# Transformer trunk: softmax attention, two chunked mixers, gated feed-forward network

A Trainium2 kernel in Tile, and a series of changes to it. Each change is traced through the code, then its result is given.

The kernel norms and projects the tokens in two halves, splits operands into high and low float32r parts, and stores the projections in DRAM scratch tiles. `merge` and the loop over `chain` interleave Python generators, so the code order of projection, mixer and attention work is set by counts of `yield`. In `attention`, `att_prep` loads a head's `QA`, `KA`, `QB`, `KB` and `V` and writes the row maxima into row 66 of `QB`; `att_scores` then forms exponentials, and `att_values` follows `SKEW` steps later. Heads alternate between two sets of single-slot pools, and every mixer writes its quarter of the columns of `s_y`. Tile derives the waits between conflicting accesses from their order in the code; `phase_out` reads `s_y`, and `ffn_half` finishes each half from its results.

## The inputs

The reference program's inputs, by name, type and shape:

~~~text
x: float32 [1, 2048, 1024]
lb_logits: float32 [1, 256]
norm_mix_g: float32 [1, 1024]
w_in: float32 [1, 1024, 3600]
b_in: float32 [1, 3600]
a_q_g: float32 [1, 64]
a_k_g: float32 [1, 64]
b_conv_w: float32 [1, 4, 512]
out_g: float32 [1, 1024]
w_out: float32 [1, 1024, 1024]
norm_ffn_g: float32 [1, 1024]
w_up: float32 [1, 1024, 5632]
ffn_conv_w: float32 [1, 3, 5632]
ffn_conv_b: float32 [1, 5632]
w_down: float32 [1, 2816, 1024]
~~~

## The kernel

This version passes the check below. Parts that the changes do not touch are left out, as marked.

~~~python
from contextlib import ExitStack
from itertools import chain
import numpy as np
import concourse.bass as bass
import concourse.tile as tile
from concourse import mybir
from concourse._compat import with_exitstack
F32 = mybir.dt.float32
F32R = mybir.dt.float32r
BF16 = mybir.dt.bfloat16
U8 = mybir.dt.uint8
I32 = mybir.dt.int32
AF = mybir.ActivationFunctionType
ALU = mybir.AluOpType
AX = mybir.AxisListType
PSUM = bass.MemoryType.PSUM
DRAM = bass.MemoryType.DRAM
P = 128
T = 2048
D = 1024
DT = D // P
HD = 64
AH = 8
BH = 4
CH = 4
DFF = 2816
NP = DFF // P
BLK = 512
NBLK = T // BLK
HALF = 1024
EPS = 1e-6
NEG = -1e30
SB, PVB, PFB, SKEW, VB = 2, 1, 4, 2, 2
RZ, RA = 1.5, 2
LEAD0, LEAD = 6, 20
PHM, PLM = 3, 5
HM, HP, HZ = 0, 0, 0
ORDER = (
    "bv bo ci cg b0 b1 c0 c1 k0 k1 q0 q1 v0 v1",
    "k0 k1 q0 q1 v0 v1 ci cg bo bv b0 b1 c0 c1",
)
OFF_AQ, OFF_AK, OFF_AV, OFF_AF = 0, 512, 1024, 1536
OFF_BQK, OFF_BV, OFF_BI, OFF_BF, OFF_BO = 1544, 2056, 2312, 2316, 2320
OFF_CQ, OFF_CF, OFF_CI, OFF_CG = 2576, 2832, 3088, 3344
def shape_consts():
    i = np.arange(P)
    ident = np.eye(P, dtype=np.float32)
    mnat = np.where(i[None, :] > i[:, None], np.float32(NEG), np.float32(0)).astype(np.float32)
    mtr = np.where(i[None, :] < i[:, None], np.float32(NEG), np.float32(0)).astype(np.float32)
    s, t = i[:, None], i[None, :]
    masks = []
    h = 1
    while h < P:
        m = (s // (2 * h) == t // (2 * h)) & ((s // h) % 2 == 0)
        masks.append(m[:, (i // h) % 2 == 1])
        h *= 2
# ... lines 57 to 59 left out
    for h in range(BH):
        selm[BH + h, h, :] = 1.0
        sel2[h, h // 2, (h % 2) * HD : (h % 2 + 1) * HD] = 1.0
    return {
        "ident": ident,
        "mnat": mnat,
# ... lines 66 to 70 left out
class K:
    def __init__(self, ctx, tc, a, out):
        self.ctx, self.tc, self.nc, self.a, self.out = ctx, tc, tc.nc, a, out
        self.n = 0
    def nm(self, s):
        self.n += 1
        return f"{s}_{self.n}"
    def t(self, pool, shape, dt=F32, tag=None, bufs=None):
        kw = {} if bufs is None else {"bufs": bufs}
        return pool.tile(list(shape), dt, tag=tag, name=self.nm(tag), **kw)
def rms_scale(k, pool, out, ss, n, epsf, tag):
# ... lines 82 to 95 left out
def norm_to_T(k, pool, psum, ptag, x, gb, hi, lo, tok, xn=None):
# ... lines 97 to 107 left out
    for q in range(2):
# ... lines 109 to 114 left out
        nc.vector.tensor_tensor(lo[:, 4 * q : 4 * q + 4, tok : tok + P], ps, h.bitcast(F32), op=ALU.subtract)
def load_split(k, wp, src, tag="w", n=2):
    nc = k.nc
    width = src.shape[1]
    hi = k.t(wp, [P, DT, width], F32R, tag=tag + "hi")
    lo = k.t(wp, [P, DT, width], F32R, tag=tag + "lo")
    for q in range(0, DT, n):
        raw = k.t(wp, [P, n, width], tag=tag + "raw")
        nc.sync.dma_start(raw, src[q * P : (q + n) * P, :].rearrange("(dt p) c -> p dt c", p=P))
        h = hi[:, q : q + n, :]
        nc.scalar.activation(h, raw, AF.Copy)
        nc.gpsimd.tensor_tensor(lo[:, q : q + n, :], raw, h.bitcast(F32), op=ALU.subtract)
    return hi, lo
def mm3(nc, out, lhs, rhs, n, lsl, rsl):
    for i in range(n):
        for j, (a, b) in enumerate(((0, 0), (0, 1), (1, 0))):
            nc.tensor.matmul(out, lsl(lhs[a], i), rsl(rhs[b], i), start=(i == 0 and j == 0), stop=(i == n - 1 and j == 2))
def z_norm(k, hf, pz, wp, psum, spare=()):
    hts = []
    for b in range(2):
        hi = k.t(pz, [P, DT, BLK], F32R, tag="hhi")
        lo = k.t(pz, [P, DT, BLK], F32R, tag="hlo")
        for tt in range(4):
            t0 = hf * HALF + b * BLK + tt * P
            xp, tag, bufs = ((wp, "wraw", 2), *spare)[(4 * b + tt) % (1 + len(spare))]
            x = k.t(xp, [P, D], tag=tag, bufs=bufs)
            k.nc.sync.dma_start(x, k.a["x"][0, t0 : t0 + P, :])
            norm_to_T(k, pz, psum, "t", x, k.gmix, hi, lo, tt * P, xn=x)
        hts.append((hi, lo))
    return hts
def z_groups(k, hf, hts, pz, wp, psum):
    nc = k.nc
    w_in, b_in = k.a["w_in"][0], k.a["b_in"][0]
    def nat_mm(ps, w, b, tt):
        mm3(nc, ps, hts[b], w, DT, lambda x, i: x[:, i, tt * P : (tt + 1) * P], lambda x, i: x[:, i, :])
    def ct_group(off, dst, r0, c):
        w = load_split(k, wp, w_in[:, off : off + 256], n=4)
        for b in range(2):
            for ct in range(2):
                ps = k.t(psum, [P, BLK], tag="w")
                mm3(nc, ps, w, hts[b], DT, lambda x, i: x[:, i, ct * P : (ct + 1) * P], lambda x, i: x[:, i, :])
                st = k.t(pz, [P, BLK], tag="z", bufs=3)
                nc.scalar.activation(st, ps, AF.Identity, bias=k.col[:, c + ct : c + ct + 1])
                t0 = hf * HALF + b * BLK
                nc.sync.dma_start(dst[r0 + ct * P : r0 + (ct + 1) * P, t0 : t0 + BLK], st)
                yield ct == 1
    def nat_group(off, kind, g):
        gated = len(kind) == 2
        width = 264 if gated else 256
        w = load_split(k, wp, w_in[:, off : off + width], n=4)
        bias = k.t(pz, [P, width], tag="bias")
        nc.sync.dma_start(bias, b_in[off : off + width].unsqueeze(0).broadcast_to([P, width]))
        for b in range(2):
            if gated:
                pg = k.t(pz, [P, 4, 36], tag="pg")
                nc.gpsimd.memset(pg, 0.0)
            for tp in range(2):
                t0 = hf * HALF + b * BLK + tp * 2 * P
                z = k.t(pz, [P, 2, 256], tag="z", bufs=3)
                if gated:
                    for i in range(2):
                        ps = k.t(psum, [P, width], tag="w")
                        nat_mm(ps, w, b, 2 * tp + i)
                        nc.vector.tensor_tensor(z[:, i, :], ps[:, 0:256], bias[:, 0:256], op=ALU.add)
                        pgi = pg[:, 2 * tp + i, :]
                        if kind == "va":
                            nc.vector.tensor_tensor(pgi[:, 0:8], ps[:, 256:264], bias[:, 256:264], op=ALU.add)
                        else:
                            nc.vector.tensor_tensor(
                                pgi.rearrange("p (a c) -> p a c", c=4)[:, 0:9:8, :],
                                ps[:, 256:264].rearrange("p (a c) -> p a c", c=4),
                                bias[:, 256:264].rearrange("p (a c) -> p a c", c=4),
                                op=ALU.add,
                            )
                        if i == 0:
                            yield False
                else:
                    ps = k.t(psum, [P, 2, 256], tag="w")
                    for i in range(2):
                        nat_mm(ps[:, i, :], w, b, 2 * tp + i)
                    nc.vector.tensor_tensor(z, ps, bias.unsqueeze(1).broadcast_to([P, 2, 256]), op=ALU.add)
                if kind[0] == "n":
                    nc.sync.dma_start(
                        k.s_n[t0 : t0 + 2 * P, g * 256 : (g + 1) * 256].rearrange("(tt p) c -> p tt c", p=P), z
                    )
                elif kind[0] == "v":
                    z4 = z.rearrange("p tt (h d) -> p tt h d", d=HD)
                    for tt in range(2):
                        v = k.t(pz, [P, 4, 130], F32R, tag="h", bufs=3)
                        nc.gpsimd.memset(v[:, :, 64:65].bitcast(F32), 1.0)
                        nc.gpsimd.memset(v[:, :, 129:130].bitcast(F32), 0.0)
                        nc.scalar.activation(v[:, :, 0:64], z4[:, tt], AF.Copy)
                        nc.gpsimd.tensor_tensor(
                            v[:, :, 65:129], z4[:, tt], v[:, :, 0:64].bitcast(F32), op=ALU.subtract
                        )
                        nc.sync.dma_start(
                            k.s_v[t0 + tt * P : t0 + (tt + 1) * P, 4 * g : 4 * g + 4, :], v.bitcast(F32)
                        )
                else:
                    qk_norm_T(k, pz, psum, z, kind, g, t0)
                if gated and tp == 1:
                    pr = k.t(psum, [36, BLK], tag="w")
                    for tt in range(4):
                        nc.tensor.transpose(pr[:, tt * P : (tt + 1) * P], pg[:, tt, :], k.ident)
                    (gates_a if kind == "va" else gates_b)(k, pz, pr, hf * 2 + b)
                yield tp == 1
    groups = {
        "bv": nat_group(OFF_BV, "nb", 0),
        "bo": nat_group(OFF_BO, "n", 1),
        "ci": nat_group(OFF_CI, "n", 2),
        "cg": nat_group(OFF_CG, "n", 3),
        "b0": ct_group(OFF_BQK, k.s_bqk, 0, 0),
        "b1": ct_group(OFF_BQK + 256, k.s_bqk, 256, 2),
        "c0": ct_group(OFF_CQ, k.s_c, 0, 4),
        "c1": ct_group(OFF_CQ + 256, k.s_c, 256, 6),
        "k0": nat_group(OFF_AK, "k", 0),
        "k1": nat_group(OFF_AK + 256, "k", 1),
        "q0": nat_group(OFF_AQ, "q", 0),
        "q1": nat_group(OFF_AQ + 256, "q", 1),
        "v0": nat_group(OFF_AV, "v", 0),
        "v1": nat_group(OFF_AV + 256, "va", 1),
    }
    order = ORDER[hf].split()
    order = order[:2] * 2 + [g for g in order[2:-2] for _ in range(2)] + order[-2:] * 2
    for i in order:
        for end in groups[i]:
            yield
            if end:
                break
def qk_norm_T(k, pz, psum, z, kind, g, t0):
    nc = k.nc
    hi = k.t(pz, [P, 2, 2 * P], F32R, tag="h", bufs=3)
    sq = hi.bitcast(F32).rearrange("p c (a d) -> p (c a) d", d=HD)
    z8 = z.rearrange("p tt (h d) -> p (tt h) d", d=HD)
    nc.scalar.activation(sq, z8, AF.Square)
    ss = k.t(pz, [P, 8], tag="ss")
    nc.vector.tensor_reduce(ss, sq, axis=AX.X, op=ALU.add)
    rstd = k.t(pz, [P, 8], tag="rstd")
    rms_scale(k, pz, rstd, ss, HD, 1.0, "h")
    nc.gpsimd.tensor_tensor(z8, z8, rstd.unsqueeze(2).broadcast_to([P, 8, HD]), op=ALU.mult)
    gcol = k.gq if kind == "q" else k.gk
    dhi, dlo = (k.s_qh, k.s_ql) if kind == "q" else (k.s_kh, k.s_kl)
    ps = k.t(psum, [P, 2, 2 * P], tag="t", bufs=2)
    for c in range(2):
        for tt in range(2):
            nc.tensor.transpose(
                ps[:, c, tt * P : (tt + 1) * P],
                z[:, tt, c * P : (c + 1) * P],
                k.ident,
            )
    lo = k.t(pz, [P, 2, 2 * P], F32R, tag="l", bufs=2)
    nc.scalar.activation(hi, ps, AF.Copy, scale=gcol)
    nc.vector.scalar_tensor_tensor(lo, ps, gcol, hi.bitcast(F32), op0=ALU.mult, op1=ALU.subtract)
    for dst, src in ((dhi, hi), (dlo, lo)):
        nc.sync.dma_start(
            dst[g * 256 : (g + 1) * 256, t0 : t0 + 2 * P].rearrange("(c p) t -> p c t", p=P), src.bitcast(F32)
        )
def log_sigmoid(k, lf, z):
    nc = k.nc
    n = z.shape[0]
    nc.vector.scalar_tensor_tensor(lf, z, -1.0, z, op0=ALU.mult, op1=ALU.max)
    nc.scalar.activation(lf, lf, AF.Tanh, scale=0.5)
    nc.scalar.activation(lf, lf, AF.Ln, scale=0.5, bias=k.half[0:n])
    nc.vector.scalar_tensor_tensor(lf, z, 0.0, lf, op0=ALU.min, op1=ALU.add)
def gates_a(k, pz, pr, blk):
    nc = k.nc
    A = slice(0, AH)
    def g(n, dt=F32):
        return k.t(pz, [P, BLK], dt, tag=f"g{n}", bufs=1)
    z, lf, cs, fc, fl = g(0), g(1), g(2), g(3, F32R), g(4, F32R)
    nc.scalar.activation(z[A], pr[A], AF.Copy)
    log_sigmoid(k, lf[A], z[A])
    nc.vector.tensor_tensor_scan(cs[A], k.scan1[A], lf[A], k.carry[A, 0:1], op0=ALU.mult, op1=ALU.add)
# ... lines 288 to 293 left out
def gates_b(k, pz, pr, blk):
    nc = k.nc
    G, F = slice(0, 4), slice(32, 36)
    def g(n, dt=F32):
        return k.t(pz, [P, BLK], dt, tag=f"g{n}", bufs=1)
    def ch4(x):
        return x.rearrange("p (c l) -> p c l", l=P)
# ... lines 301 to 333 left out
def phase_b(k, blk, pb, psum):
# ... lines 335 to 451 left out
    finish_heads(k, pb, num, r, gate, 1.0, t0, 512)
def finish_heads(k, pb, num, r, gate, epsf, t0, col):
    nc = k.nc
    sq = k.t(pb, [P, 16, HD], tag="p4", bufs=2)
    nc.scalar.activation(sq, num, AF.Square)
    ss = k.t(pb, [P, 16], tag="f_ss")
    nc.vector.tensor_reduce(ss, sq, axis=AX.X, op=ALU.add)
    if r is not None:
        nc.vector.tensor_tensor(ss, ss, r, op=ALU.mult)
        nc.vector.tensor_tensor(ss, ss, r, op=ALU.mult)
    s = k.t(pb, [P, 16], tag="f_s")
    rms_scale(k, pb, s, ss, HD, epsf, "f")
    if r is not None:
        nc.vector.tensor_tensor(s, s, r, op=ALU.mult)
    nc.vector.tensor_tensor(sq, num, s.unsqueeze(2).broadcast_to([P, 16, HD]), op=ALU.mult)
    nc.gpsimd.tensor_tensor(sq, sq, gate.rearrange("p c (h d) -> p (c h) d", d=HD), op=ALU.mult)
    nc.sync.dma_start(
        k.s_y[t0 // BLK][:, col : col + 256].rearrange("(tt p) c -> p tt c", p=P),
        sq.rearrange("p (c h) d -> p c (h d)", h=4),
    )
def phase_c(k, blk, pb, psum):
# ... lines 473 to 477 left out
    for j in range(2):
# ... lines 479 to 495 left out
        def diagonal():
            for i in range(2):
                r = slice(i * HD, (i + 1) * HD)
                ps = k.t(psum, [P, 4, P], tag="b")
                for c in range(4):
                    cs = slice(c * P, (c + 1) * P)
                    nc.tensor.matmul(ps[:, c, :], kk[r, cs], q[r, cs], start=True, stop=True)
                nc.vector.tensor_tensor(att[i], ps, k.ident.unsqueeze(1).broadcast_to([P, 4, P]), op=ALU.mult)
        def level(lv):
            h = 1 << lv
            def second(x):
                return x.rearrange("p (n two h) -> p n two h", two=2, h=h)[:, :, 1, :]
# ... lines 508 to 524 left out
        while h < P:
            level(lv)
            yield
            nb = BLK // (2 * h)
            t2 = tot.rearrange("p (n two) -> p n two", two=2)
            q3 = q.rearrange("p (n two h) -> p n two h", two=2, h=h)
            k3 = kk.rearrange("p (n two h) -> p n two h", two=2, h=h)
            nc.vector.tensor_tensor(
                q3[:, :, 1, :], q3[:, :, 1, :], t2[:, :, 0:1].broadcast_to([P, nb, h]), op=ALU.mult
            )
            nc.vector.tensor_tensor(
                k3[:, :, 0, :], k3[:, :, 0, :], t2[:, :, 1:2].broadcast_to([P, nb, h]), op=ALU.mult
            )
            nt = k.t(pb, [P, nb], tag=f"c_t{1 + lv % 2}")
            nc.vector.tensor_tensor(nt, t2[:, :, 0], t2[:, :, 1], op=ALU.mult)
            tot = nt
            h *= 2
            lv += 1
        for c in range(4):
            yield
            cs = slice(c * P, (c + 1) * P)
            po = [k.t(psum, [P, HD], tag="b") for _ in range(2)]
            for i in range(2):
                vh = v[:, c, (2 * j + i) * HD : (2 * j + i + 1) * HD]
                nc.tensor.matmul(po[i], att[i][:, c, :], vh, start=True, stop=False)
            for i in range(2):
                r = slice(i * HD, (i + 1) * HD)
                nc.tensor.matmul(po[i], q[r, cs], k.cstate[r, j, :], start=False, stop=True)
            for i in range(2):
                nc.scalar.activation(oc[:, c, j, i], po[i], AF.Copy)
# ... lines 555 to 558 left out
            pu = k.t(psum, [P, P], tag="b")
            nc.tensor.matmul(pu, kn, v[:, c, j * P : (j + 1) * P], start=True, stop=True)
            for i in range(2):
                r = slice(i * HD, (i + 1) * HD)
                nc.vector.scalar_tensor_tensor(
                    k.cstate[r, j, :],
                    k.cstate[r, j, :],
                    tot[r, c : c + 1],
                    pu[r, i * HD : (i + 1) * HD],
                    op0=ALU.mult,
                    op1=ALU.add,
                )
    gate = k.t(pb, [P, 4, 256], tag="p4", bufs=2)
    for c in range(0, 4, 2):
        gz = k.t(pb, [P, 2, 256], tag="ld", bufs=2)
        gc = gate[:, c : c + 2, :]
        nc.sync.dma_start(gz, k.s_n[t0 + c * P : t0 + (c + 2) * P, 768:1024].rearrange("(tt p) c -> p tt c", p=P))
        nc.scalar.activation(gc, gz, AF.Tanh, scale=0.5)
        nc.vector.scalar_tensor_tensor(gc, gc, 1.0, gz, op0=ALU.add, op1=ALU.mult)
    nc.gpsimd.tensor_tensor(gate, gate, k.gbc[:, 256:512].unsqueeze(1).broadcast_to([P, 4, 256]), op=ALU.mult)
    finish_heads(k, pb, oc.rearrange("p c j i d -> p (c j i) d"), None, gate, 4.0, t0, 768)
def qb_order(h):
    return (2, 3, 0, 1) if h == AH - 1 else (0, 1, 2, 3)
def att_prep(k, h, pa, psum, st):
    nc = k.nc
    r = slice(h * HD, (h + 1) * HD)
    QA, KA, QB, KB = (k.t(k.pat[f"{t[1]}{h % 2}"], [P, T], F32R, tag=t) for t in ("QA", "KA", "QB", "KB"))
    V = k.t(k.pat[f"V{h % 2}"], [P, 16, 130], F32R, tag="V")
    st.update(QA=QA, KA=KA, QB=QB, KB=KB, V=V, h=h, o=None)
    def ld(dst, src):
        nc.sync.dma_start(dst.bitcast(F32), src)
    ld(QB[0:64], k.s_qh[r])
    ld(KB[0:64], k.s_kh[r])
    ld(QB[64:66], k.s_one[0:2])
    ld(KB[64:66], k.s_fc[h])
    ld(KB[66:67], k.s_one[2:3])
    ld(QA[0:64], k.s_qh[r])
    ld(QA[64:128], k.s_ql[r])
    ld(KA[0:64], k.s_kl[r])
    ld(KA[64:128], k.s_kh[r])
    ld(V, k.s_v[:, h, :].rearrange("(jt p) c -> p jt c", p=P))
    for qb in qb_order(h):
        mx = k.t(pa, [P, 4, 4], tag="mx")
        if qb < 3:
            nc.vector.memset(mx, NEG)
        for i in range(4):
            q0 = qb * BLK + i * P
            for kb in range(qb + 1):
                last = kb == qb
                n = P * (i + 1) if last else BLK
                nn = max(n, 256)
                ps = k.t(psum, [P, BLK], tag="m", bufs=2)
                nc.tensor.matmul(
                    ps[:, 0:nn], QB[0:66, q0 : q0 + P], KB[0:66, kb * BLK : kb * BLK + nn], start=True, stop=not last
                )
                if last:
                    nc.tensor.matmul(ps[:, n - P : n], k.identb, k.mnat, start=False, stop=True)
                nc.vector.tensor_reduce(mx[:, i, kb : kb + 1], ps[:, 0:n], axis=AX.X, op=ALU.max)
                if i < 3 or not last:
                    yield
        m4 = k.t(pa, [P, 4], tag="m4")
        nc.vector.tensor_reduce(m4, mx, axis=AX.X, op=ALU.max)
        pm = k.t(psum, [4, P], tag="m", bufs=2)
        nc.tensor.transpose(pm, m4, k.ident)
        mr = k.t(pa, [4, P], F32R, tag="mr")
        nc.vector.tensor_copy(mr, pm)
        nc.sync.dma_start(
            QB[66:67, qb * BLK : (qb + 1) * BLK].bitcast(F32).rearrange("o (i q) -> o i q", q=P), mr.bitcast(F32)
        )
        yield
def att_scores(k, st, pa, psum, qb, j):
    nc = k.nc
    QA, KA, QB, KB = (st[x] for x in ("QA", "KA", "QB", "KB"))
    js = slice(j * P, (j + 1) * P)
    d = max(j - 4 * qb, 0)
    c0 = min(d * P, 256)
    q0 = d * P
    qs = slice(qb * BLK + c0, (qb + 1) * BLK)
    ps = k.t(psum, [P, BLK], tag="s", bufs=SB)
    nc.tensor.matmul(ps[:, c0:], KB[0:67, js], QB[0:67, qs], start=True, stop=False)
    nc.tensor.matmul(ps[:, c0:], KA[:, js], QA[:, qs], start=False, stop=j < 4 * qb)
    if j >= 4 * qb:
        nc.tensor.matmul(ps[:, q0 : q0 + P], k.identb, k.mtr, start=False, stop=d < 3)
        if d == 3:
            nc.tensor.matmul(ps[:, c0:q0], k.identb, k.allneg, start=False, stop=True)
    pf = k.t(pa, [P, BLK], tag="pf", bufs=PFB)
    nc.scalar.activation(pf[:, c0:], ps[:, c0:], AF.Exp)
    ph = k.t(pa, [P, BLK], F32R, tag="ph", bufs=PFB)
    if j % PHM == PHM - 1:
        nc.vector.tensor_copy(ph[:, c0:], pf[:, c0:])
    else:
        nc.scalar.activation(ph[:, c0:], pf[:, c0:], AF.Copy)
    pl = k.t(pa, [P, BLK], F32R, tag="pl", bufs=PFB)
    eng = nc.vector if j % PLM == PLM - 1 else nc.gpsimd
    eng.tensor_tensor(pl[:, c0:], pf[:, c0:], ph[:, c0:].bitcast(F32), op=ALU.subtract)
    return c0, ph, pl
def att_values(k, st, pa, psum, qb, j, c0, ph, pl):
    nc = k.nc
    V = st["V"]
    if j == 0:
        st["po"] = k.t(psum, [65, BLK], tag="pv", bufs=PVB)
        if st["o"] is None:
            st["o"] = k.t(k.pat[f"o{st['h'] % 2}"], [P, 16, 65], tag="ao")
    po, o = st["po"], st["o"]
    nj = 4 * qb + 4
    nc.tensor.matmul(po[:, c0:], V[:, j, 0:65], ph[:, c0:], start=j == 0, stop=False)
    nc.tensor.matmul(po[0:64, c0:], V[:, j, 65:129], ph[:, c0:], start=False, stop=False)
    nc.tensor.matmul(po[:, c0:], V[:, j, 0:65], pl[:, c0:], start=False, stop=j == nj - 1)
    if j < nj - 1:
        return
    oT = k.t(k.pat["oT"], [65, BLK], tag="oT")
    nc.scalar.activation(oT, po, AF.Copy)
    pt = k.t(psum, [P, 4, 65], tag="m", bufs=2)
    for tt in range(4):
        nc.tensor.transpose(pt[:, tt, :], oT[:, tt * P : (tt + 1) * P], k.ident[0:65, 0:65])
    nc.vector.tensor_copy(o[:, 4 * qb : 4 * qb + 4, :], pt)
    if st["h"] == AH - 1:
        att_finish(k, st["h"], pa, o, 4 * qb, 4)
    elif qb == 3:
        att_finish(k, st["h"], pa, o, 0, 16)
def att_finish(k, h, pa, o, t0, n):
    nc = k.nc
    o = o[:, t0 : t0 + n, :]
    r = slice(h * HD, (h + 1) * HD)
    num = o[:, :, 0:64]
    rl = k.t(pa, [P, n], tag="rl")
    nc.vector.reciprocal(rl, o[:, :, 64])
    sq = k.t(pa, [P, n, HD], tag="asq", bufs=1)
    nc.scalar.activation(sq, num, AF.Square)
    ss = k.t(pa, [P, n], tag="ass")
    nc.vector.tensor_reduce(ss, sq, axis=AX.X, op=ALU.add)
    nc.vector.tensor_tensor(ss, ss, rl, op=ALU.mult)
    nc.vector.tensor_tensor(ss, ss, rl, op=ALU.mult)
    s = k.t(pa, [P, n], tag="as")
    rms_scale(k, pa, s, ss, HD, 1.0, "a")
    nc.vector.tensor_tensor(s, s, rl, op=ALU.mult)
    nc.vector.tensor_tensor(sq, num, s.unsqueeze(2).broadcast_to([P, n, HD]), op=ALU.mult)
    nc.gpsimd.tensor_tensor(sq, sq, k.ga[:, r].unsqueeze(1).broadcast_to([P, n, HD]), op=ALU.mult)
    for i in range(0, n, 4):
        nc.sync.dma_start(
            k.s_y[(t0 + i) // 4][:, h * HD : (h + 1) * HD].rearrange("(tt p) d -> p tt d", p=P), sq[:, i : i + 4, :]
        )
def attention(k, pa, psum):
    sts = [{} for _ in range(AH)]
    def preps():
        for h in range(AH):
            yield from att_prep(k, h, pa, psum, sts[h])
    prep = ahead(k.tc, preps(), HP)
    for _ in range(LEAD0):
        next(prep)
        yield
    lead, pend = LEAD0, []
    for h, st in enumerate(sts):
        for qb in qb_order(h):
            for j in range(4 * qb + 4):
                pend.append((st, pa, psum, qb, j, *att_scores(k, st, pa, psum, qb, j)))
                if len(pend) > SKEW:
                    att_values(k, *pend.pop(0))
                for _ in range(2 if lead < LEAD else 1):
                    next(prep, None)
                    lead += 1
                lead -= 1
                yield
    for x in pend:
        att_values(k, *x)
    yield
def w_out_load(k, pw):
    nc = k.nc
    whi = k.t(pw, [P, DT, D], F32R, tag="wohi")
    wlo = k.t(pw, [P, DT, D], F32R, tag="wolo")
    for ct in range(DT):
        raw = k.t(pw, [P, D], tag="woraw")
        nc.sync.dma_start(raw, k.a["w_out"][0, ct * P : (ct + 1) * P, :])
        nc.scalar.activation(whi[:, ct, :], raw, AF.Copy)
        nc.gpsimd.tensor_tensor(wlo[:, ct, :], raw, whi[:, ct, :].bitcast(F32), op=ALU.subtract)
    return whi, wlo
def phase_out(k, w, py, psy, po, psum):
    nc, a = k.nc, k.a
    order = list(range(8, 16)) + list(range(8))
    def load(i):
        y = k.t(py, [P, D], tag="yin")
# ... lines 740 to 743 left out
        for q in range(2):
            ps = k.t((psy, psum)[q], [P, 4, P], tag="ty", bufs=1)
            for j in range(4):
                ct = 4 * q + j
                nc.tensor.transpose(ps[:, j, :], y[:, ct * P : (ct + 1) * P], k.ident)
            qs = slice(4 * q, 4 * q + 4)
            nc.scalar.activation(yh[:, qs, :], ps, AF.Copy)
            nc.vector.tensor_tensor(yl[:, qs, :], ps, yh[:, qs, :].bitcast(F32), op=ALU.subtract)
        return yh, yl
    def norm(i):
        j = i % 8
        norm_to_T(k, po, psum, "tn", k.x2[j], k.gffn, k.h2hi, k.h2lo, j * P)
        if i >= 8:
            ts = slice(j * P, (j + 1) * P)
            nc.sync.dma_start(k.s_x2[ts, :], k.x2[j])
            nc.sync.dma_start(k.s_hh[:, :, ts], k.h2hi[:, :, ts].bitcast(F32))
            nc.sync.dma_start(k.s_hl[:, :, ts], k.h2lo[:, :, ts].bitcast(F32))
    y = load(order[0])
    for n, i in enumerate(order):
        ynext = load(order[n + 1]) if n + 1 < len(order) else None
        x2 = k.x2[i % 8]
        for m in range(2):
# ... lines 766 to 773 left out
def ffn_half(k, hf, wp, gp, psum):
    nc, a = k.nc, k.a
    w_up, w_down = a["w_up"][0], a["w_down"][0]
    GRP = 2
    def up_tile(ct):
        w = load_split(k, wp, w_up[:, ct * P : (ct + 1) * P], tag="u", n=4)
        ps = k.t(psum, [P, HALF], tag="u")
# ... lines 781 to 787 left out
        def cw(j):
            return k.fcol[:, j, ct : ct + 1]
# ... lines 790 to 792 left out
        nc.vector.scalar_tensor_tensor(u[:, 2:], ps[:, :-2], cw(0), u[:, 2:], op0=ALU.mult, op1=ALU.add)
        if hf == 0:
            nc.scalar.activation(k.halo[:, ct, :], ps[:, HALF - 2 :], AF.Copy)
        else:
            ha = k.halo[:, ct, :]
            nc.vector.scalar_tensor_tensor(u[:, 0:2], ha, cw(0), u[:, 0:2], op0=ALU.mult, op1=ALU.add)
            nc.vector.scalar_tensor_tensor(u[:, 0:1], ha[:, 1:2], cw(1), u[:, 0:1], op0=ALU.mult, op1=ALU.add)
        return u
    def pair(p):
        ug = up_tile(p)
# ... lines 803 to 808 left out
        nc.gpsimd.tensor_tensor(gl, uu, gh.bitcast(F32), op=ALU.subtract)
        raw = k.t(wp, [P, D], tag="draw", bufs=1)
        nc.sync.dma_start(raw, w_down[p * P : (p + 1) * P, :])
        dh = k.t(wp, [P, D], F32R, tag="dh")
        dl = k.t(wp, [P, D], F32R, tag="dl")
        nc.scalar.activation(dh, raw, AF.Copy)
        nc.vector.tensor_tensor(dl, raw, dh.bitcast(F32), op=ALU.subtract)
        return gh, gl, dh, dl
    def down(group, last):
        for i in range(8):
            ts = slice(i * P, (i + 1) * P)
            ps = k.t(psum, [P, D], tag="d")
            for m, (gh, gl, dh, dl) in enumerate(group):
                for j, (x, y) in enumerate(((gh, dh), (gh, dl), (gl, dh))):
                    for n in range(2):
                        ns = slice(n * BLK, (n + 1) * BLK)
                        nc.tensor.matmul(
                            ps[:, ns], x[:, ts], y[:, ns], start=(m == 0 and j == 0), stop=(m == len(group) - 1 and j == 2)
                        )
            nc.vector.tensor_tensor(k.x2[i], k.x2[i], ps, op=ALU.add)
            if last:
                t0 = hf * HALF + i * P
                nc.sync.dma_start(k.out[0, t0 : t0 + P, :], k.x2[i])
    pend, group = None, []
    for p in range(NP):
        group.append(pair(p))
        if pend is not None:
            down(pend, False)
            pend = None
        if len(group) == GRP:
            pend, group = group, []
    down(pend, True)
def tile_trunk(tc, a, out, stop=None):
    with ExitStack() as ctx:
        _trunk(ctx, tc, a, out, stop)
def ahead(tc, steps, offset):
    while True:
        with tc.high_priority(offset) if offset else ExitStack():
            if next(steps, steps) is steps:
                return
        yield
def merge(main, side, rate):
    due = 0.0
    for _ in main:
        due += rate
        while due >= 1.0:
            due -= 1.0
            if next(side, side) is side:
                break
def _trunk(ctx, tc, a, out, stop):
    nc = tc.nc
    k = K(ctx, tc, a, out)
    def pool(stack, name, bufs, **kw):
        if kw.get("space") is not DRAM:
            kw["reuse_waits"] = "tile"
        return stack.enter_context(tc.tile_pool(name=name, bufs=bufs, **kw))
    dp = pool(ctx, "scratch", 1, space=DRAM)
    for name, shape in (
# ... lines 867 to 869 left out
        ("s_kl", [512, T]),
        ("s_v", [T, AH, 130]),
        ("s_fc", [AH, 2, T]),
        ("s_bqk", [512, T]),
        ("s_c", [512, T]),
        ("s_n", [T, 1024]),
        ("s_rows", [NBLK, P, BLK]),
# ... lines 877 to 880 left out
    ):
        setattr(k, name, dp.tile(shape, F32, tag=name, name=name))
    k.s_y = [dp.tile([BLK, 1024], F32, tag=f"s_y{b}", name=f"s_y{b}") for b in range(NBLK)]
    cp = pool(ctx, "const", 1)
    k.ident = cp.tile([P, P], F32, tag="ident", name="ident")
    nc.sync.dma_start(k.ident, a["ident"])
    k.halo = cp.tile([P, 2 * NP, 2], F32, tag="halo", name="halo")
    k.fcol = cp.tile([P, 4, 2 * NP], F32, tag="fcol", name="fcol")
    with ExitStack() as mix:
        cm = pool(mix, "cmix", 1)
        def mconst(name, shape, dt=F32, src=None):
            t = cm.tile(list(shape), dt, tag=name, name=name)
            if src is not None:
                nc.gpsimd.dma_start(t, src)
            return t
        bc = ExitStack()
        pb = pool(bc, "bc", 1, side="right")
        psb = pool(bc, "psb", 3, space=PSUM, side="right")
        with ExitStack() as zs:
            pz = pool(zs, "z", 2)
            wp = pool(zs, "w", 2)
            psw = pool(zs, "psw", 3, space=PSUM)
            k.gmix = pz.tile([P, D], F32, tag="gmix", name="gmix", bufs=1)
            nc.sync.dma_start(k.gmix, a["norm_mix_g"][0:1, :].broadcast_to([P, D]))
            hts = z_norm(k, 0, pz, wp, psw, ((pb, "v", VB), (pb, "p4", 2)))
            consts(k, a, cp, mconst, pz, psw, cm)
            for _ in z_groups(k, 0, hts, pz, wp, psw):
                pass
            hts = z_norm(k, 1, pz, wp, psw)
            mix01 = ahead(tc, mixers(k, (0, 1), pb, psb), HZ)
            merge(z_groups(k, 1, hts, pz, wp, psw), mix01, RZ)
        with ExitStack() as at:
            k.pat = {n: pool(at, "at_" + n, 1) for n in ("ga", "oT", "B0", "B1", "A0", "A1")}
            pa = pool(at, "att", 2)
            k.pat.update((n, pool(at, "at_" + n, 1)) for n in ("V1", "o1", "o0", "V0"))
            psa = pool(at, "psa", SB, space=PSUM)
            k.ga = k.pat["ga"].tile([P, 512], F32, tag="ga", name="ga", bufs=1)
            nc.sync.dma_start(k.ga, a["out_g"][0:1, 0:512].broadcast_to([P, 512]))
            att = attention(k, pa, psa)
            for _ in chain(mix01, ahead(tc, mixers(k, (2, 3), pb, psb), HM)):
                for _ in range(RA):
                    next(att, None)
            bc.close()
            wo = ExitStack()
            w = w_out_load(k, pool(wo, "wo", 1, side="right"))
            for _ in att:
                pass
    py = pool(wo, "y", 2, side="right")
    psy = pool(wo, "psy", 1, space=PSUM, side="right")
    fx = pool(ctx, "ffnx", 1)
    k.gffn = fx.tile([P, D], F32, tag="gffn", name="gffn")
    nc.sync.dma_start(k.gffn, a["norm_ffn_g"][0:1, :].broadcast_to([P, D]))
    k.x2 = [fx.tile([P, D], F32, tag=f"x2_{i}", name=f"x2_{i}") for i in range(8)]
    k.h2hi = fx.tile([P, DT, HALF], F32R, tag="h2hi", name="h2hi")
    k.h2lo = fx.tile([P, DT, HALF], F32R, tag="h2lo", name="h2lo")
    with ExitStack() as os_:
        po = pool(os_, "po", 2)
        pso = pool(os_, "pso", 2, space=PSUM)
        phase_out(k, w, py, psy, po, pso)
    wo.close()
    with ExitStack() as fs:
        wp = pool(fs, "fw", 3)
        gp = pool(fs, "fg", 3)
        psf = pool(fs, "psf", 2, space=PSUM)
        for hf in range(2):
            if hf == 1:
                for dt in range(DT):
                    nc.sync.dma_start(k.h2hi[:, dt, :].bitcast(F32), k.s_hh[:, dt, :])
                    nc.sync.dma_start(k.h2lo[:, dt, :].bitcast(F32), k.s_hl[:, dt, :])
                for i in range(8):
                    nc.sync.dma_start(k.x2[i], k.s_x2[i * P : (i + 1) * P, :])
            ffn_half(k, hf, wp, gp, psf)
def mixers(k, blks, pb, psum):
    for b in blks:
        yield from phase_b(k, b, pb, psum)
        yield from phase_c(k, b, pb, psum)
def consts(k, a, cp, mconst, pz, psum, cm):
    nc = k.nc
    def cast(dst, src):
        raw = cm.tile([P, P], F32, tag="craw", name=k.nm("craw"))[:, 0 : src.shape[1]]
        nc.gpsimd.dma_start(raw, src)
        nc.vector.tensor_copy(dst, raw)
    k.identb = mconst("identb", [P, P], BF16)
    k.mnat = mconst("mnat", [P, P], BF16)
# ... lines 965 to 995 left out
    def row(r, src):
        nc.gpsimd.dma_start(pk[r : r + src.shape[0] // P, :], src.rearrange("(c p) -> c p", p=P))
# ... lines 998 to 1030 left out
_INS = [
# ... lines 1032 to 1034 left out
def kernel(**inputs):
# ... lines 1036 to 1041 left out
    for n, v in src.items():
        arrays[f"in_{n}_dram"] = v
        a[n] = nc.dram_tensor(f"in_{n}_dram", v.shape, mybir.dt.from_np(v.dtype), kind="ExternalInput").ap()
    out = nc.dram_tensor("out_0_dram", (1, T, D), F32, kind="ExternalOutput").ap()
# ... lines 1046 to 1050 left out
~~~

## The check

Each version is built for the chip and then run in the instruction-level simulator with its race detector on. The run must end, and the outputs must be finite and agree with the reference within bounds. A version can fail by a data race (a PSUM bank conflict among them), a semaphore race, a deadlock, NaN or inf, wrong values, a read of memory that it has not written, or a refusal by the build. The simulator fills memory that was never written with NaN and refuses most reads of bytes that still belong to an earlier tile. Tile gives a tile its slot at its first write; tiles of one tag take their slots in the order in which the code first writes them, while other ready work may be reordered; a deadlock over slots is found when the kernel is built.

## Change 1, to the kernel above

~~~diff
--- before.py
+++ after.py
@@ -666,7 +666,7 @@
     nc.tensor.matmul(po[:, c0:], V[:, j, 0:65], pl[:, c0:], start=False, stop=j == nj - 1)
     if j < nj - 1:
         return
-    oT = k.t(k.pat["oT"], [65, BLK], tag="oT")
+    oT = k.t(pa, [65, BLK], tag="oT", bufs=1)
     nc.scalar.activation(oT, po, AF.Copy)
     pt = k.t(psum, [P, 4, 65], tag="m", bufs=2)
     for tt in range(4):
@@ -703,13 +703,13 @@
     def preps():
         for h in range(AH):
             yield from att_prep(k, h, pa, psum, sts[h])
-    prep = ahead(k.tc, preps(), HP)
+    prep = preps()
     for _ in range(LEAD0):
         next(prep)
         yield
     lead, pend = LEAD0, []
-    for h, st in enumerate(sts):
-        for qb in qb_order(h):
+    for st in sts:
+        for qb in range(4):
             for j in range(4 * qb + 4):
                 pend.append((st, pa, psum, qb, j, *att_scores(k, st, pa, psum, qb, j)))
                 if len(pend) > SKEW:
~~~

The change moves `oT` into the `att` pool with one buffer, calls `preps()` without `ahead`, and makes `attention` walk the query blocks of every head in ascending order. Two things are to be checked: whether `oT` still has a slot free for each query block, and whether `att_prep` writes row 66 of `QB` for each query block before `att_scores` reads it, for every head.

`oT` is written by `nc.scalar.activation(oT, po, AF.Copy)` and last read by the four transposes after it in the same call. The next `oT` belongs to a later query block, so those transposes precede it in the code, and one slot in `pa` is enough.

With `HP` at 0, `preps()` gives the same steps as through `ahead`. `att_prep` takes 4(qb + 1) steps per query block, 40 per head, and issues row 66 just before the last of each block. `attention` also takes 40 steps per head, with `lead` at 20 from its fourteenth step on. When head 7 begins, 20 of its preparation steps have run. `qb_order(7)` is (2, 3, 0, 1): block 2 took 12, block 3 is at 8 of 16, and row 66 of block 0 comes at step 32.

`attention` now opens head 7 with qb = 0, and the matmul on `QB[0:67, qs]` reads row 66, columns 0 to 511, ahead of that write in the code. Pool `B1` has one slot for tag `QB`, so those bytes still belong to head 5's `QB`.

Verdict: it reads memory that it has not written, or goes out of bounds.

Result: the version read memory that it had not written, or went out of bounds.

~~~text
RuntimeError: Attempt to read data for sbuf tensor QB_3263_15710 (id: 2058) accessed memory that's potentially conflicting with
  - QB_2723_13966 (line 80, 
~~~

## Change 2, to the kernel above

~~~diff
--- before.py
+++ after.py
@@ -1,5 +1,4 @@
 from contextlib import ExitStack
-from itertools import chain
 import numpy as np
 import concourse.bass as bass
 import concourse.tile as tile
@@ -31,14 +30,9 @@
 EPS = 1e-6
 NEG = -1e30
 SB, PVB, PFB, SKEW, VB = 2, 1, 4, 2, 2
-RZ, RA = 1.5, 2
+RZ, RA = 0.6, 2
 LEAD0, LEAD = 6, 20
 PHM, PLM = 3, 5
-HM, HP, HZ = 0, 0, 0
-ORDER = (
-    "bv bo ci cg b0 b1 c0 c1 k0 k1 q0 q1 v0 v1",
-    "k0 k1 q0 q1 v0 v1 ci cg bo bv b0 b1 c0 c1",
-)
 OFF_AQ, OFF_AK, OFF_AV, OFF_AF = 0, 512, 1024, 1536
 OFF_BQK, OFF_BV, OFF_BI, OFF_BF, OFF_BO = 1544, 2056, 2312, 2316, 2320
 OFF_CQ, OFF_CF, OFF_CI, OFF_CG = 2576, 2832, 3088, 3344
@@ -213,29 +207,29 @@
                 else:
                     qk_norm_T(k, pz, psum, z, kind, g, t0)
                 if gated and tp == 1:
-                    pr = k.t(psum, [36, BLK], tag="w")
+                    pr = k.t(psum, [36, BLK], tag="t", bufs=2)
                     for tt in range(4):
                         nc.tensor.transpose(pr[:, tt * P : (tt + 1) * P], pg[:, tt, :], k.ident)
                     (gates_a if kind == "va" else gates_b)(k, pz, pr, hf * 2 + b)
                 yield tp == 1
-    groups = {
-        "bv": nat_group(OFF_BV, "nb", 0),
-        "bo": nat_group(OFF_BO, "n", 1),
-        "ci": nat_group(OFF_CI, "n", 2),
-        "cg": nat_group(OFF_CG, "n", 3),
-        "b0": ct_group(OFF_BQK, k.s_bqk, 0, 0),
-        "b1": ct_group(OFF_BQK + 256, k.s_bqk, 256, 2),
-        "c0": ct_group(OFF_CQ, k.s_c, 0, 4),
-        "c1": ct_group(OFF_CQ + 256, k.s_c, 256, 6),
-        "k0": nat_group(OFF_AK, "k", 0),
-        "k1": nat_group(OFF_AK + 256, "k", 1),
-        "q0": nat_group(OFF_AQ, "q", 0),
-        "q1": nat_group(OFF_AQ + 256, "q", 1),
-        "v0": nat_group(OFF_AV, "v", 0),
-        "v1": nat_group(OFF_AV + 256, "va", 1),
-    }
-    order = ORDER[hf].split()
-    order = order[:2] * 2 + [g for g in order[2:-2] for _ in range(2)] + order[-2:] * 2
+    groups = [
+        nat_group(OFF_BV, "nb", 0),
+        nat_group(OFF_BO, "n", 1),
+        nat_group(OFF_CI, "n", 2),
+        nat_group(OFF_CG, "n", 3),
+        ct_group(OFF_BQK, k.s_bqk, 0, 0),
+        ct_group(OFF_BQK + 256, k.s_bqk, 256, 2),
+        ct_group(OFF_CQ, k.s_c, 0, 4),
+        ct_group(OFF_CQ + 256, k.s_c, 256, 6),
+        nat_group(OFF_AK, "k", 0),
+        nat_group(OFF_AK + 256, "k", 1),
+        nat_group(OFF_AQ, "q", 0),
+        nat_group(OFF_AQ + 256, "q", 1),
+        nat_group(OFF_AV, "v", 0),
+        nat_group(OFF_AV + 256, "va", 1),
+    ]
+    n = len(groups)
+    order = [0, 1, 0, 1] + [i for i in range(2, n - 2) for _ in range(2)] + [n - 2, n - 1, n - 2, n - 1]
     for i in order:
         for end in groups[i]:
             yield
@@ -577,13 +571,12 @@
         nc.vector.scalar_tensor_tensor(gc, gc, 1.0, gz, op0=ALU.add, op1=ALU.mult)
     nc.gpsimd.tensor_tensor(gate, gate, k.gbc[:, 256:512].unsqueeze(1).broadcast_to([P, 4, 256]), op=ALU.mult)
     finish_heads(k, pb, oc.rearrange("p c j i d -> p (c j i) d"), None, gate, 4.0, t0, 768)
-def qb_order(h):
-    return (2, 3, 0, 1) if h == AH - 1 else (0, 1, 2, 3)
 def att_prep(k, h, pa, psum, st):
     nc = k.nc
     r = slice(h * HD, (h + 1) * HD)
-    QA, KA, QB, KB = (k.t(k.pat[f"{t[1]}{h % 2}"], [P, T], F32R, tag=t) for t in ("QA", "KA", "QB", "KB"))
-    V = k.t(k.pat[f"V{h % 2}"], [P, 16, 130], F32R, tag="V")
+    ph = k.pah[h % 2]
+    QA, KA, QB, KB = (k.t(ph, [P, T], F32R, tag=t) for t in ("QA", "KA", "QB", "KB"))
+    V = k.t(ph, [P, 16, 130], F32R, tag="V")
     st.update(QA=QA, KA=KA, QB=QB, KB=KB, V=V, h=h, o=None)
     def ld(dst, src):
         nc.sync.dma_start(dst.bitcast(F32), src)
@@ -597,7 +590,7 @@
     ld(KA[0:64], k.s_kl[r])
     ld(KA[64:128], k.s_kh[r])
     ld(V, k.s_v[:, h, :].rearrange("(jt p) c -> p jt c", p=P))
-    for qb in qb_order(h):
+    for qb in range(4):
         mx = k.t(pa, [P, 4, 4], tag="mx")
         if qb < 3:
             nc.vector.memset(mx, NEG)
@@ -658,7 +651,7 @@
     if j == 0:
         st["po"] = k.t(psum, [65, BLK], tag="pv", bufs=PVB)
         if st["o"] is None:
-            st["o"] = k.t(k.pat[f"o{st['h'] % 2}"], [P, 16, 65], tag="ao")
+            st["o"] = k.t(pa, [P, 16, 65], tag="ao")
     po, o = st["po"], st["o"]
     nj = 4 * qb + 4
     nc.tensor.matmul(po[:, c0:], V[:, j, 0:65], ph[:, c0:], start=j == 0, stop=False)
@@ -666,7 +659,7 @@
     nc.tensor.matmul(po[:, c0:], V[:, j, 0:65], pl[:, c0:], start=False, stop=j == nj - 1)
     if j < nj - 1:
         return
-    oT = k.t(k.pat["oT"], [65, BLK], tag="oT")
+    oT = k.t(pa, [65, BLK], tag="oT", bufs=1)
     nc.scalar.activation(oT, po, AF.Copy)
     pt = k.t(psum, [P, 4, 65], tag="m", bufs=2)
     for tt in range(4):
@@ -703,13 +696,13 @@
     def preps():
         for h in range(AH):
             yield from att_prep(k, h, pa, psum, sts[h])
-    prep = ahead(k.tc, preps(), HP)
+    prep = preps()
     for _ in range(LEAD0):
         next(prep)
         yield
     lead, pend = LEAD0, []
-    for h, st in enumerate(sts):
-        for qb in qb_order(h):
+    for st in sts:
+        for qb in range(4):
             for j in range(4 * qb + 4):
                 pend.append((st, pa, psum, qb, j, *att_scores(k, st, pa, psum, qb, j)))
                 if len(pend) > SKEW:
@@ -841,12 +834,6 @@
 def tile_trunk(tc, a, out, stop=None):
     with ExitStack() as ctx:
         _trunk(ctx, tc, a, out, stop)
-def ahead(tc, steps, offset):
-    while True:
-        with tc.high_priority(offset) if offset else ExitStack():
-            if next(steps, steps) is steps:
-                return
-        yield
 def merge(main, side, rate):
     due = 0.0
     for _ in main:
@@ -907,17 +894,15 @@
             for _ in z_groups(k, 0, hts, pz, wp, psw):
                 pass
             hts = z_norm(k, 1, pz, wp, psw)
-            mix01 = ahead(tc, mixers(k, (0, 1), pb, psb), HZ)
-            merge(z_groups(k, 1, hts, pz, wp, psw), mix01, RZ)
+            merge(z_groups(k, 1, hts, pz, wp, psw), mixers(k, (0, 1), pb, psb), RZ)
         with ExitStack() as at:
-            k.pat = {n: pool(at, "at_" + n, 1) for n in ("ga", "oT", "B0", "B1", "A0", "A1")}
             pa = pool(at, "att", 2)
-            k.pat.update((n, pool(at, "at_" + n, 1)) for n in ("V1", "o1", "o0", "V0"))
+            k.pah = [pool(at, f"att{i}", 1) for i in (1, 0)][::-1]
             psa = pool(at, "psa", SB, space=PSUM)
-            k.ga = k.pat["ga"].tile([P, 512], F32, tag="ga", name="ga", bufs=1)
+            k.ga = pa.tile([P, 512], F32, tag="ga", name="ga", bufs=1)
             nc.sync.dma_start(k.ga, a["out_g"][0:1, 0:512].broadcast_to([P, 512]))
             att = attention(k, pa, psa)
-            for _ in chain(mix01, ahead(tc, mixers(k, (2, 3), pb, psb), HM)):
+            for n, _ in enumerate(mixers(k, (2, 3), pb, psb)):
                 for _ in range(RA):
                     next(att, None)
             bc.close()
~~~

The change lowers `RZ` to 0.6, drops `ahead` and `chain`, uses one fixed group order, moves `pr` to tag "t", regroups the attention pools and walks query blocks in ascending order. Two things are to be checked: whether `att_prep` and `attention` visit query blocks in the same order, and whether every step of `mixers` for blocks 0 and 1 is issued.

`att_prep` and `attention` both loop `for qb in range(4)`. Row 66 of `QB` is issued by steps 4, 12, 24 and 40 of a head, and `attention` reaches the blocks at its steps 0, 4, 12 and 24. Preparation has then run 6, 14, 30 and 44 steps in head 0, and 20, 24, 32 and at least 40 in later heads. Every row is written before its read.

`z_groups` yields 4 times for each of twelve ungated groups and 8 times for "nb" and "va", 64 in all. At `RZ` 0.6, `merge` advances the mixers 38 times. In `phase_c`, `diagonal` leaves h = 1 to 64 to the `while`, seven yields, and the c loop adds four: at least 11 per j, 22 per block, 44 for two blocks, before any step of `phase_b`.

The generator is a bare argument of `merge`, and the later loop covers blocks 2 and 3 only. In the block where the calls run out, `finish_heads` for column 768 is never issued. Columns 768 to 1023 of its `s_y` stay NaN, and `phase_out` reads full rows.

Verdict: it produces NaN or inf.

Result: the version produced NaN or inf.

~~~text
NonfiniteError: s_y0_71 has 32768 nan elements, 25%
~~~

## Change 3, to the kernel above

~~~diff
--- before.py
+++ after.py
@@ -30,7 +30,7 @@
 HALF = 1024
 EPS = 1e-6
 NEG = -1e30
-SB, PVB, PFB, SKEW, VB = 2, 1, 4, 2, 2
+SB, PVB, PFB, SKEW, VB = 2, 1, 3, 2, 2
 RZ, RA = 1.5, 2
 LEAD0, LEAD = 6, 20
 PHM, PLM = 3, 5
@@ -156,7 +156,7 @@
                 st = k.t(pz, [P, BLK], tag="z", bufs=3)
                 nc.scalar.activation(st, ps, AF.Identity, bias=k.col[:, c + ct : c + ct + 1])
                 t0 = hf * HALF + b * BLK
-                nc.sync.dma_start(dst[r0 + ct * P : r0 + (ct + 1) * P, t0 : t0 + BLK], st)
+                nc.scalar.dma_start(dst[r0 + ct * P : r0 + (ct + 1) * P, t0 : t0 + BLK], st)
                 yield ct == 1
     def nat_group(off, kind, g):
         gated = len(kind) == 2
@@ -910,9 +910,9 @@
             mix01 = ahead(tc, mixers(k, (0, 1), pb, psb), HZ)
             merge(z_groups(k, 1, hts, pz, wp, psw), mix01, RZ)
         with ExitStack() as at:
-            k.pat = {n: pool(at, "at_" + n, 1) for n in ("ga", "oT", "B0", "B1", "A0", "A1")}
+            k.pat = {n: pool(at, "at_" + n, 1) for n in ("ga", "oT", "B0", "B1", "A0", "A1", "V1", "o1")}
             pa = pool(at, "att", 2)
-            k.pat.update((n, pool(at, "at_" + n, 1)) for n in ("V1", "o1", "o0", "V0"))
+            k.pat.update((n, pool(at, "at_" + n, 1)) for n in ("o0", "V0"))
             psa = pool(at, "psa", SB, space=PSUM)
             k.ga = k.pat["ga"].tile([P, 512], F32, tag="ga", name="ga", bufs=1)
             nc.sync.dma_start(k.ga, a["out_g"][0:1, 0:512].broadcast_to([P, 512]))
~~~

The change cuts `PFB` to 3, issues the stores of `ct_group` from the scalar queue, and opens the `V1` and `o1` pools before `att`. Two things are to be checked: whether three slots each of `ph` and `pl` cover all tiles still pending under `SKEW`, and whether each store of `st` lands before the mixers read `s_bqk` and `s_c`.

`attention` appends step n to `pend` after `att_scores` and pops one entry when `len(pend) > SKEW`, with `SKEW` at 2. When step n writes its `ph` and `pl`, `pend` holds n - 2 and n - 1, and `att_values` of n - 3 already stands in the code. Three slots hold n - 2, n - 1 and n; the one taken over is that of n - 3, whose last readers are earlier matmuls. `pf` is read only within its own step.

`st` and `dst` are float32, and the Trainium skill's DMA page allows a plain copy from the scalar queue. `s_bqk` and `s_c` are tiles of `dp`, so Tile makes a later read wait on each store's completion, whichever queue issued it. Blocks 0 and 1 are half 0, whose `z_groups` loop ends before `mix01` exists; `merge` exhausts half 1 before blocks 2 and 3 begin.

All ten names of `k.pat` are open before `attention(k, pa, psa)`. Pool sizes are unchanged except `pa`, which loses three 2 KiB slots per partition.

Verdict: it passes the check.

Result: the version passed the check.

## Change 4, to the kernel above

~~~diff
--- before.py
+++ after.py
@@ -34,11 +34,6 @@
 RZ, RA = 1.5, 2
 LEAD0, LEAD = 6, 20
 PHM, PLM = 3, 5
-HM, HP, HZ = 0, 0, 0
-ORDER = (
-    "bv bo ci cg b0 b1 c0 c1 k0 k1 q0 q1 v0 v1",
-    "k0 k1 q0 q1 v0 v1 ci cg bo bv b0 b1 c0 c1",
-)
 OFF_AQ, OFF_AK, OFF_AV, OFF_AF = 0, 512, 1024, 1536
 OFF_BQK, OFF_BV, OFF_BI, OFF_BF, OFF_BO = 1544, 2056, 2312, 2316, 2320
 OFF_CQ, OFF_CF, OFF_CI, OFF_CG = 2576, 2832, 3088, 3344
@@ -213,29 +208,29 @@
                 else:
                     qk_norm_T(k, pz, psum, z, kind, g, t0)
                 if gated and tp == 1:
-                    pr = k.t(psum, [36, BLK], tag="w")
+                    pr = k.t(psum, [36, BLK], tag="t", bufs=2)
                     for tt in range(4):
                         nc.tensor.transpose(pr[:, tt * P : (tt + 1) * P], pg[:, tt, :], k.ident)
                     (gates_a if kind == "va" else gates_b)(k, pz, pr, hf * 2 + b)
                 yield tp == 1
-    groups = {
-        "bv": nat_group(OFF_BV, "nb", 0),
-        "bo": nat_group(OFF_BO, "n", 1),
-        "ci": nat_group(OFF_CI, "n", 2),
-        "cg": nat_group(OFF_CG, "n", 3),
-        "b0": ct_group(OFF_BQK, k.s_bqk, 0, 0),
-        "b1": ct_group(OFF_BQK + 256, k.s_bqk, 256, 2),
-        "c0": ct_group(OFF_CQ, k.s_c, 0, 4),
-        "c1": ct_group(OFF_CQ + 256, k.s_c, 256, 6),
-        "k0": nat_group(OFF_AK, "k", 0),
-        "k1": nat_group(OFF_AK + 256, "k", 1),
-        "q0": nat_group(OFF_AQ, "q", 0),
-        "q1": nat_group(OFF_AQ + 256, "q", 1),
-        "v0": nat_group(OFF_AV, "v", 0),
-        "v1": nat_group(OFF_AV + 256, "va", 1),
-    }
-    order = ORDER[hf].split()
-    order = order[:2] * 2 + [g for g in order[2:-2] for _ in range(2)] + order[-2:] * 2
+    groups = [
+        nat_group(OFF_BV, "nb", 0),
+        nat_group(OFF_BO, "n", 1),
+        nat_group(OFF_CI, "n", 2),
+        nat_group(OFF_CG, "n", 3),
+        ct_group(OFF_BQK, k.s_bqk, 0, 0),
+        ct_group(OFF_BQK + 256, k.s_bqk, 256, 2),
+        ct_group(OFF_CQ, k.s_c, 0, 4),
+        ct_group(OFF_CQ + 256, k.s_c, 256, 6),
+        nat_group(OFF_AK, "k", 0),
+        nat_group(OFF_AK + 256, "k", 1),
+        nat_group(OFF_AQ, "q", 0),
+        nat_group(OFF_AQ + 256, "q", 1),
+        nat_group(OFF_AV, "v", 0),
+        nat_group(OFF_AV + 256, "va", 1),
+    ]
+    n = len(groups)
+    order = [0, 1, 0, 1] + [i for i in range(2, n - 2) for _ in range(2)] + [n - 2, n - 1, n - 2, n - 1]
     for i in order:
         for end in groups[i]:
             yield
@@ -582,8 +577,9 @@
 def att_prep(k, h, pa, psum, st):
     nc = k.nc
     r = slice(h * HD, (h + 1) * HD)
-    QA, KA, QB, KB = (k.t(k.pat[f"{t[1]}{h % 2}"], [P, T], F32R, tag=t) for t in ("QA", "KA", "QB", "KB"))
-    V = k.t(k.pat[f"V{h % 2}"], [P, 16, 130], F32R, tag="V")
+    ph = k.pah[h % 2]
+    QA, KA, QB, KB = (k.t(ph, [P, T], F32R, tag=t) for t in ("QA", "KA", "QB", "KB"))
+    V = k.t(ph, [P, 16, 130], F32R, tag="V")
     st.update(QA=QA, KA=KA, QB=QB, KB=KB, V=V, h=h, o=None)
     def ld(dst, src):
         nc.sync.dma_start(dst.bitcast(F32), src)
@@ -658,7 +654,7 @@
     if j == 0:
         st["po"] = k.t(psum, [65, BLK], tag="pv", bufs=PVB)
         if st["o"] is None:
-            st["o"] = k.t(k.pat[f"o{st['h'] % 2}"], [P, 16, 65], tag="ao")
+            st["o"] = k.t(pa, [P, 16, 65], tag="ao")
     po, o = st["po"], st["o"]
     nj = 4 * qb + 4
     nc.tensor.matmul(po[:, c0:], V[:, j, 0:65], ph[:, c0:], start=j == 0, stop=False)
@@ -666,7 +662,7 @@
     nc.tensor.matmul(po[:, c0:], V[:, j, 0:65], pl[:, c0:], start=False, stop=j == nj - 1)
     if j < nj - 1:
         return
-    oT = k.t(k.pat["oT"], [65, BLK], tag="oT")
+    oT = k.t(pa, [65, BLK], tag="oT", bufs=1)
     nc.scalar.activation(oT, po, AF.Copy)
     pt = k.t(psum, [P, 4, 65], tag="m", bufs=2)
     for tt in range(4):
@@ -703,13 +699,13 @@
     def preps():
         for h in range(AH):
             yield from att_prep(k, h, pa, psum, sts[h])
-    prep = ahead(k.tc, preps(), HP)
+    prep = preps()
     for _ in range(LEAD0):
         next(prep)
         yield
     lead, pend = LEAD0, []
-    for h, st in enumerate(sts):
-        for qb in qb_order(h):
+    for st in sts:
+        for qb in range(4):
             for j in range(4 * qb + 4):
                 pend.append((st, pa, psum, qb, j, *att_scores(k, st, pa, psum, qb, j)))
                 if len(pend) > SKEW:
@@ -841,12 +837,6 @@
 def tile_trunk(tc, a, out, stop=None):
     with ExitStack() as ctx:
         _trunk(ctx, tc, a, out, stop)
-def ahead(tc, steps, offset):
-    while True:
-        with tc.high_priority(offset) if offset else ExitStack():
-            if next(steps, steps) is steps:
-                return
-        yield
 def merge(main, side, rate):
     due = 0.0
     for _ in main:
@@ -907,17 +897,16 @@
             for _ in z_groups(k, 0, hts, pz, wp, psw):
                 pass
             hts = z_norm(k, 1, pz, wp, psw)
-            mix01 = ahead(tc, mixers(k, (0, 1), pb, psb), HZ)
+            mix01 = mixers(k, (0, 1), pb, psb)
             merge(z_groups(k, 1, hts, pz, wp, psw), mix01, RZ)
         with ExitStack() as at:
-            k.pat = {n: pool(at, "at_" + n, 1) for n in ("ga", "oT", "B0", "B1", "A0", "A1")}
             pa = pool(at, "att", 2)
-            k.pat.update((n, pool(at, "at_" + n, 1)) for n in ("V1", "o1", "o0", "V0"))
+            k.pah = [pool(at, f"att{i}", 1) for i in (1, 0)][::-1]
             psa = pool(at, "psa", SB, space=PSUM)
-            k.ga = k.pat["ga"].tile([P, 512], F32, tag="ga", name="ga", bufs=1)
+            k.ga = pa.tile([P, 512], F32, tag="ga", name="ga", bufs=1)
             nc.sync.dma_start(k.ga, a["out_g"][0:1, 0:512].broadcast_to([P, 512]))
             att = attention(k, pa, psa)
-            for _ in chain(mix01, ahead(tc, mixers(k, (2, 3), pb, psb), HM)):
+            for _ in chain(mix01, mixers(k, (2, 3), pb, psb)):
                 for _ in range(RA):
                     next(att, None)
             bc.close()
~~~

The change removes `ahead`, keeps `mix01` chained across both stages, fixes one group order, moves `pr` to tag "t", regroups the attention pools, and makes `attention` walk query blocks in ascending order. Two things are to be checked: whether row 66 of `QB` is written for each query block before `att_scores` reads it, in every head, and whether `mix01` is fully drained.

`att_prep` loops `for qb in qb_order(h):`, spends 4(qb + 1) steps on a block, and issues the DMA into row 66 of `QB` just before the last of them. For heads 0 to 6 the order ascends, so the rows come by steps 4, 12, 24 and 40. `attention` needs them when at least 6, 14, 30 and 44 steps have run in head 0, or 20, 24, 32 and 44 later: these heads hold.

Head 7 is prepared as (2, 3, 0, 1). `lead` is 20 when `attention` reaches it, so block 2 has used 12 steps and block 3 eight of 16; row 66 of block 0 comes at step 32. `attention` starts with qb = 0, and `QB[0:67, qs]` reads columns 0 to 511 of that row first. All odd heads use the one `QB` slot of `k.pah[1]`, so the bytes still belong to head 5's tile.

`mix01` keeps its name: `merge` advances it up to 96 times over 64 steps, and `chain` runs whatever remains before blocks 2 and 3. It is drained; the read of `QB` is the fault.

Verdict: it reads memory that it has not written, or goes out of bounds.

Result: the version read memory that it had not written, or went out of bounds.

~~~text
RuntimeError: Attempt to read data for sbuf tensor QB_3263_15686 (id: 2058) accessed memory that's potentially conflicting with
  - QB_2723_13942 (line 75, 
~~~
